# A change to a kernel

A Trainium2 kernel in raw Bass. Each change is traced through the code before it is run; then its result is given, and at the end why.

## The inputs

From the reference program:

~~~python
D_MODEL = 2048
BATCH = 1
SEQ = 256
DEPTH = 1
MIX_WIDTH = D_MODEL
RWKV_WIDTH = MIX_WIDTH // 2
RWKV_HEAD = 64
RWKV_HEADS = RWKV_WIDTH // RWKV_HEAD
DECAY_LORA = 64
AAA_LORA = 64
GATE_LORA = 160
RWKV_LN_EPS = 64e-5
ATT_WIDTH = MIX_WIDTH - RWKV_WIDTH
ATT_HEAD = 128
ATT_HEADS = ATT_WIDTH // ATT_HEAD
ATT_KV_HEADS = 2
IDX_HEADS = 16
IDX_HEAD = 64
TOPK_MAX = 256
Q_BLOCK = 128
ROPE_THETA = 500000.0
N_MEM = 256
CROSS_HEADS = 4
CROSS_HEAD = 128
D_FF = 4 * D_MODEL
NORM_EPS = 1e-5
RWKV_SPLITS = (RWKV_WIDTH, RWKV_WIDTH, RWKV_WIDTH, DECAY_LORA, AAA_LORA, GATE_LORA)
ATT_SPLITS = (ATT_WIDTH, ATT_KV_HEADS * ATT_HEAD, ATT_KV_HEADS * ATT_HEAD,
              IDX_HEADS * IDX_HEAD, IDX_HEAD, IDX_HEADS)
RWKV_COLS = sum(RWKV_SPLITS)
ATT_COLS = sum(ATT_SPLITS)
IN_COLS = RWKV_COLS + ATT_COLS
CHUNK = 64
N_META = 16
HEAD_DIM = 128
SB_HEADS = 8
FOX_HEADS = 8
SB_WIDTH = SB_HEADS * HEAD_DIM
FOX_WIDTH = FOX_HEADS * HEAD_DIM
MIX_WIDTH_2 = SB_WIDTH + FOX_WIDTH
def setup_inputs(seed=0):
    out = dict(first_inputs(seed))
    for name, value in second_inputs(seed + 1).items():
        if name != "x":
            out[name + "_2"] = value
    return out
def setup_inputs(seed=0):
    import zlib
    import numpy as np
    out = dict(_drawn_inputs(seed))
    spreads = {}
    factors = {'lnx_w': 3.428,
     'lnx_b': 3.432,
     'norm_cross': 7.908,
     'norm_mem': 5.568,
     'fox_q_gain_2': 5.643,
     'fox_k_gain_2': 6.148,
     'sb_out_gain_2': 8.11,
     'fox_out_gain_2': 13.262,
     'norm_ffn_2': 7.985}
    for name, (base, spread) in spreads.items():
        noise = np.random.default_rng([zlib.crc32(name.encode()), seed]).standard_normal(out[name].shape)
        drawn = base * np.exp(spread * noise) if base else spread * noise
        out[name] = jnp.asarray(drawn.astype(out[name].dtype))
    for name, factor in factors.items():
        out[name] = (out[name] * factor).astype(out[name].dtype)
    return out
~~~

## The kernel

This version passes the check below. Parts that the changes do not touch are left out, as marked.

~~~python
import numpy as np
import concourse.bass as bass
from concourse import mybir
from concourse.alu_op_type import AluOpType as ALU
from contextlib import ExitStack
FP32 = mybir.dt.float32
I32 = mybir.dt.int32
U32 = mybir.dt.uint32
FP32R = mybir.dt.float32r
ACT = mybir.ActivationFunctionType
AX = mybir.AxisListType.X
P = 128
D = 2048
SEQ = 256
TILES = SEQ // P
META = 16
CTX = META + SEQ
SLABS = D // P
# ... lines 19 to 32 left out
E_HEADS, E_TOP, N_KEYS = 8, 16, 128
# ... lines 34 to 43 left out
CHUNK = 512
SLOTS = 4
SLOT_SLABS = 2
PARTS = 4
AHEAD = 3
# ... lines 49 to 55 left out
    def __init__(self, name, w, k, col0, widths, tok, per_body, lo=META, hi=CTX, row0=0, packed=False, near=False):
# ... lines 57 to 59 left out
        self.lo, self.hi, self.packed, self.near = lo, hi, packed, near
        self.tiles = k // (P * SLOT_SLABS)
# ... lines 62 to 73 left out
def lay_out(products):
    turn, slab, used = 0, 0, [0] * 8
    for g in products:
# ... lines 77 to 79 left out
        used = [u + g.uses(b) * g.bodies for b, u in enumerate(used)]
class Chain:
    def __init__(self, eng, sem):
        self.eng, self.sem, self.n = eng, sem, 0
    def __call__(self, ins):
        self.n += 1
        ins.then_inc(self.sem, 1)
        self.eng.wait_ge(self.sem, self.n)
        return self.n
def build(nc, A, out):
    with ExitStack() as ctx:
        sems = {}
        def sem(name):
            if name not in sems:
                sems[name] = ctx.enter_context(nc.semaphore(name))
            return sems[name]
        TOTAL = 53120
        X0 = 14816
        XN, RING = SLABS * CTX, SLOTS * SLOT_SLABS * CHUNK
        BASE = X0 + 2 * XN
# ... lines 100 to 106 stand in the diff
        for name, off, n in (("w_hi", RING, PARTS * CHUNK), ("w_lo", RING + PARTS * CHUNK, PARTS * CHUNK),
                             ("x_hi", X0, XN), ("x_lo", X0 + XN, XN),
                             ("hid_hi", BASE, FF * SEQ // 2 // P), ("hid_lo", BASE + FF * SEQ // 2 // P, FF * SEQ // 2 // P),
                             ("mem_hi", MEM_AT, TILES * D), ("mem_lo", MEM_AT + TILES * D, TILES * D),
                             ("logit_hi", LOGIT_AT, SLABS * HEADS2), ("logit_lo", LOGIT_AT + SLABS * HEADS2, SLABS * HEADS2), ("", TOTAL, 0)):
            if off > place:
                ctx.enter_context(nc.sbuf_tensor(f"space_{place}", [P, off - place], FP32))
            if n:
                parts[off] = ctx.enter_context(nc.sbuf_tensor(name, [P, n], FP32R))
            place = off + n
        ints = ctx.enter_context(nc.sbuf_tensor("ints", [P, 32], I32))
        acc = ctx.enter_context(nc.psum_tensor("acc", [P, 8, CHUNK], FP32))
        top = [0]
        def at(off, *shape):
            n = 1
            for s in shape:
                n *= s
            assert off + n <= TOTAL, (off, n)
            v = zone_all[:, off - BASE:off - BASE + n] if off >= BASE else lasting[:, off:off + n]
            assert off >= BASE or off + n <= BASE
            if len(shape) == 2:
                v = v.rearrange("p (a b) -> p a b", a=shape[0])
            if len(shape) == 3:
                v = v.rearrange("p (a b c) -> p a b c", a=shape[0], b=shape[1])
            return v
        def part_at(off, *shape):
            n = shape[0] * shape[1]
            return parts[off][:, 0:n].rearrange("p (a b) -> p a b", a=shape[0])
# ... lines 135 to 145 left out
        ident = take(P)
# ... lines 147 to 162 left out
        bank = lambda k: acc[:, k, :]
# ... lines 164 to 181 left out
        zone = base
# ... lines 183 to 276 left out
        logit_w = tuple(part_at(LOGIT_AT + n * SLABS * HEADS2, SLABS, HEADS2) for n in range(2))
        assert z <= TOTAL, z
# ... lines 279 to 287 left out
        fox_turned = parts[BASE + FF * SEQ // 2 // P]
        fox_bank = lambda c, t: bank(3 if (c, t) == (1, 1) else 7)
        foxT = tuple(fox_turned[:, n * 8 * SEQ:(n + 1) * 8 * SEQ].rearrange("p (s c) -> p s c", s=8) for n in range(2))
        C_AT, HALF_D = X0 + 1024, D // 2
# ... lines 292 to 294 left out
        subk = at(z, 2 * E_HEADS, P); z += 2 * E_HEADS * P
        z = C_AT + TILES * P * N_KEYS // 2
        subkT = at(z, 2 * E_HEADS, P); z += 2 * E_HEADS * P
        free_row_at = z
        z = C_AT + TILES * P * N_KEYS - 2 * TILES * D - 3472
        best1 = at(z, 2 * E_HEADS, E_TOP)
        split_keys = at(z, 2 * TILES, P)
        z += 2 * E_HEADS * E_TOP
        bestf = at(z, 2 * E_HEADS, E_TOP); z += 2 * E_HEADS * E_TOP
        work1 = at(z, 256); z += 256
        best2 = at(z, TILES, E_HEADS, E_TOP); z += TILES * E_HEADS * E_TOP
        hot = at(z, E_HEADS * E_TOP, E_TOP); z += E_HEADS * E_TOP * E_TOP
        picked = at(z, 3, E_HEADS * E_TOP); z += 3 * E_HEADS * E_TOP
        iota16 = at(z, E_TOP); z += E_TOP
        assert free_row_at + D <= z - 3472
        scores_at = z
        scores = at(z, TILES, 2 * E_HEADS * N_KEYS); z += TILES * 2 * E_HEADS * N_KEYS
        hb_at = z
        hb = at(z, TILES, D); z += TILES * D
        assert z == C_AT + TILES * P * N_KEYS
# ... lines 315 to 318 left out
        assert z <= TOTAL, z
        z = diag_at - 8 - 5 * P
        experts = at(z, TILES, P).bitcast(U32); z += TILES * P
# ... lines 322 to 325 left out
        half_rows_no = at(z, TILES, P).bitcast(U32); z += TILES * P
        coefT = at(z, TILES, P); z += TILES * P
        assert z <= diag_at + 2 * TILES * CTX
        keysT = small[:, 40:552].rearrange("p (k s) -> p k s", k=2 * TILES)
        junk = hot.rearrange("p a b -> p (a b)")
        U_SPOTS = [base + 4096, base + 6144, half_rows_at, half_rows_at + D, free_row_at] + [n * D for n in range(4)]
# ... lines 332 to 358 stand in the diff
            Product("in0", w("w_in"), D, 0, [CHUNK] * 2, True, 2),
            Product("cross_k", w("w_kv_cross"), D, 0, [CHUNK], False, 1, 0, SEQ),
            Product("cross_v", w("w_kv_cross"), D, C_W, [CHUNK], True, 1, 0, SEQ),
# ... lines 362 to 382 left out
        TURNS = sum(g.turns * g.bodies for g in G.values())
        tile_full = [sem(f"tile_full{i}") for i in range(SLOTS)]
        hi_ready, lo_ready = sem("hi_ready"), sem("lo_ready")
        slab_used = sem("slab_used")
        acc_free = [sem(f"acc_free{i}") for i in range(8)]
        def chunk_done(eng, g, c, i=0):
            eng.wait_ge(slab_used, g.slab(i, c, g.slabs - 1) + PARTS + 1)
# ... lines 390 to 404 left out
        s_ss, s_var, s_sd, s_rstd, s_xn = (sem(n) for n in (
            "squares_summed", "variance_ready", "deviation_ready", "scale_ready", "normed_ready"))
        s_xd = sem("normed_second_ready")
        s_tr, s_xh, s_xT = sem("transposed"), sem("x_hi_ready"), sem("xT_ready")
        s_const, s_vec, s_act, s_pool = sem("const_ready"), sem("vector_step"), sem("scalar_step"), sem("pool_step")
        s_gain, s_x, s_mem = sem("gain_rows_loaded"), sem("x_loaded"), sem("mem_loaded")
        s_rows0, s_gt, s_gains, s_pos = sem("gain_rows_cleared"), sem("gains_turned"), sem("gains_ready"), sem("positions_loaded")
# ... lines 412 to 420 left out
        g_pe, g_ve, g_ac = sem("group_products"), sem("group_vector"), sem("group_scalar")
# ... lines 422 to 444 left out
        def loop(eng, n, body, first=0):
            if n == first + 1:
                body(first)
            elif n > first:
                with eng.Fori(first, n) as i:
                    body(i)
        s_shift_k, s_shift_v, s_shift_lora = sem("shifted_k_loaded"), sem("shifted_v_loaded"), sem("shifted_lora_loaded")
        s_shift, s_mixed, s_par, s_lora = sem("shifted_loaded"), sem("mixed"), sem("params_loaded"), sem("lora_loaded")
        s_tanh, s_sig, s_lt, s_lT = sem("tanh_done"), sem("gate_sigmoid"), sem("lora_turned"), sem("loraT_ready")
        s_zd, s_ad, s_gd, s_cd = sem("z_done"), sem("a_done"), sem("g_done"), sem("c_done")
        s_zv, s_av, s_ze, s_ae, s_ld, s_kss, s_ksd = (sem(n) for n in (
            "z_biased", "a_biased", "z_sigmoid", "a_sigmoid", "logd_ready", "kk_summed", "kk_root"))
        s_cp, s_ea, s_en, s_kd, s_ep, s_el, s_gate = (sem(n) for n in (
            "c_before", "exp_before", "exp_minus", "key_scaled", "exp_plus", "elementwise", "gate_copied"))
        s_yr0, s_lnx, s_yv, s_ysd, s_yr, s_out = (sem(n) for n in (
            "y_rooted", "lnx_loaded", "y_var", "y_sd", "y_rwkv", "out_written"))
        a_S, a_sm, a_pr, a_T, a_PT, a_O, a_done = (sem(n) for n in (
# ... lines 462 to 473 left out
        def hooks(first, second, calls, ahead=0):
            found = {first: {}, second: {}}
            for n, f in sorted(calls, key=lambda e: e[0]):
                name, key = places(first, second, n, ahead)
                before = found[name].get(key)
                found[name][key] = f if before is None else (lambda f=f, before=before: (before(), f()))
            return found[first], found[second]
        step_at = lambda k: 3 * k + 1
        s_ang, s_trig, s_rope, s_kturn, s_kT2 = (sem(n) for n in ("angle_ready", "sines_ready", "rotated", "keys_turned", "keyT_ready"))
        s_qturn, s_qT2, s_ix, s_rel, s_acc2 = (sem(n) for n in (
            "queries_turned", "queryT_ready", "index_product", "relu_ready", "index_added"))
        s_meta, s_c2, s_vt, s_vr, s_lg, s_lf0, s_lf1, s_lf2, s_ct, s_cc = (sem(n) for n in (
            "meta_loaded", "const2_ready", "values_turned", "values_read", "logits_done", "logits_biased", "logits_log",
            "cum_ready", "cum_turned", "cum_column"))
        s_lw = sem("logit_weights_split")
        s_fs, s_fp, s_fr, s_fn, s_l, s_mg, s_erow = (sem(n) for n in (
            "fox_squares", "fox_sums", "fox_roots", "fox_normed", "stick_log", "merged_ready", "expert_rows_loaded"))
        s_sk, s_skT, s_sp, s_sc, s_bs, s_be, s_ix0, s_dot, s_gelu, s_hb = (sem(n) for n in (
            "subkeys_turned", "subkeysT_ready", "key_scores_done", "key_scores_read", "best_shifted", "best_exp",
            "experts_ready", "dots_ready", "gelu_done", "hb_ready"))
        s_diag, s_coefs = sem("diagonals_ready"), sem("coefs_ready")
        u_full = [sem(f"u_row_full{n}") for n in range(16)]
        v_full = [sem(f"half_row_full{n}") for n in range(4)]
        s_dotted, s_wpe, s_wdve = sem("u_row_dotted"), sem("half_row_weighed_pe"), sem("half_row_weighed_dve")
# ... lines 498 to 504 stand in the diff
        @block.sync
        def _(sp):
            def load_params():
                chunk_done(sp, G["cross_v"], 0)
                sp.dma_start(w0, A["w_decay0"][0].partition_broadcast(P)).then_inc(s_par, 16)
                for n, name in enumerate(("a0", "k_k", "k_a")):
                    sp.dma_start(params[:, n], A[name][0].partition_broadcast(P)).then_inc(s_par, 16)
            def stream(g):
                rows = g.w.rearrange("(s p) n -> p s n", p=P)
                def body(i):
                    for c in range(g.per_body):
# ... lines 516 to 518 left out
                        for j in range(g.tiles):
                            slot = g.tile(i, c, j)[0]
                            if g.slab0 or c or j >= SLOTS:
                                sp.wait_ge(lo_ready, g.slab(i, c, SLOT_SLABS * (j + 1 - SLOTS)))
                            cols = bass.ds(i * (g.per_body * CHUNK) + g.col0 + c * CHUNK, width)
                            r0 = g.row0 // P + SLOT_SLABS * j
                            sp.dma_start(ring[:, slot, :, 0:width], rows[:, r0:r0 + SLOT_SLABS, cols]
                                         ).then_inc(tile_full[slot], 16)
                loop(sp, g.bodies, body)
            for t in range(TILES):
                sp.dma_start(h[:, t], A["x"][0, t * P:(t + 1) * P, :]).then_inc(s_x, 16)
            sp.wait_ge(s_rows0, 1)
            for row, rows, name in GAIN_ROWS:
                sp.dma_start(gain_rows[row:row + rows], A[name][0].rearrange("(s p) -> s p", p=P)).then_inc(s_gain, 16)
            sp.dma_start(gain_rows[BIAS_ROW:BIAS_ROW + 1, 0:HEADS2], A["b_forget_2"]).then_inc(s_gain, 16)
            for g in G.values():
                stream(g)
# ... lines 536 to 553 stand in the diff
                sp.dma_start(out[0, t * P:(t + 1) * P, cols], h[:, t, cols]).then_inc(s_out, 16)
            sp.wait_ge(s_out, 16 * 4 * TILES)
        @block.gpsimd
        def _(pool):
# ... lines 558 to 565 left out
            def rests(*names, after={}):
                for name in names:
                    g = G[name]
                    def body(i):
                        for c in range(g.per_body):
                            width = g.widths[c]
                            for s in range(g.slabs):
                                slot, k = g.tile(i, c, s // SLOT_SLABS)[0], s % PARTS
                                pool.wait_ge(hi_ready, g.slab(i, c, s) + 1)
                                pool.tensor_tensor(w_lo[:, k, 0:width], ring[:, slot, s % SLOT_SLABS, 0:width],
                                                   w_hi[:, k, 0:width].bitcast(FP32), ALU.subtract).then_inc(lo_ready, 1)
# ... lines 577 to 661 left out
            pool.wait_ge(lo_ready, G["mix"].slab(0, 0, 0))
# ... lines 663 to 665 left out
            pool.dma_start(w_logit, A["w_in_2"][0].rearrange("(s p) n -> p s n", p=P)[:, :, 7 * W2:C_IN]).then_inc(s_meta, 16)
# ... lines 667 to 669 left out
            pool.wait_ge(s_meta, 16)
            step(pool.tensor_copy(logit_w[0], w_logit))
            TT(logit_w[1], w_logit, logit_w[0].bitcast(FP32), ALU.subtract).then_inc(s_lw, 1)
            rests("fox_kv", "fox_q", "sb_k", "sb_q", "sb_v", "fox_gate", "out2_fox", "out2_sb")
# ... lines 674 to 684 stand in the diff
                    out=u_rows[b], out_offset=None, in_=A["peer_u_2"][0],
                    in_offset=bass.IndirectOffsetOnAxis(ap=experts[:, t, j:j + 1], axis=0)
                ).then_inc(u_full[U_SEM[q]], 16)
            v_halves = A["peer_v_2"][0].rearrange("e (c d) -> (e c) d", c=2)
            def gather_v(q):
# ... lines 690 to 695 stand in the diff
                    pool.wait_ge(s_dotted, 4)
                pool.indirect_dma_start(
                    out=half_rows[b], out_offset=None, in_=v_halves,
                    in_offset=bass.IndirectOffsetOnAxis(ap=half_rows_no[:, t, j:j + 1], axis=0)
                ).then_inc(v_full[b], 16)
            early = ((2, 15), (3, 2), (3, 5), (3, 8), (3, 11))
            rests("query", after={at_: lambda q=q: gather_u(q) for q, at_ in enumerate(early)})
            pool.wait_ge(lo_ready, G["query"].slab(0, 3, SLABS - 1) + 1)
# ... lines 704 to 706 left out
            for q in range(7, U_SLOTS):
                if q == 13:
                    pool.wait_ge(s_sp, 4)
# ... lines 710 to 723 stand in the diff
            def norm_start(name, src, rows=P, xn=xn):
                act.activation(xn[0:rows, 0], src(0), ACT.Square, accum_out=ssum[0:rows, 0:1]).then_inc(s_ss, 1)
            def norm_finish(name, src, rows=P, xn=xn):
                tiles = norm_tiles[name]
                act.wait_ge(s_var, norm_no[name] + 1)
                act.activation(rstd[0:rows, 0:tiles], var[0:rows, 0:tiles], ACT.Sqrt).then_inc(s_sd, 1)
                act.wait_ge(s_rstd, norm_no[name] + 1)
                act.activation(xn[0:rows, 0], src(0), ACT.Copy, scale=var[0:rows, 0:1]).then_inc(s_xn, 1)
# ... lines 732 to 734 left out
            def hi(g, i, c, s, width=None):
                width = width or g.widths[min(c, len(g.widths) - 1)]
                slot, turn = g.tile(i, c, s // SLOT_SLABS)
                if s % SLOT_SLABS == 0:
                    act.wait_ge(tile_full[slot], 16 * turn)
                act.wait_ge(slab_used, g.slab(i, c, s) + 1)
                act.activation(w_hi[:, s % PARTS, 0:width], ring[:, slot, s % SLOT_SLABS, 0:width], ACT.Copy).then_inc(hi_ready, 1)
            def round_and_read(g, read=lambda i, c: None, before_last=None, between={}, rounded=AHEAD, at_first={}):
                def chunk(i, c, last, hooks, done=AHEAD):
                    for s in range(done, g.slabs):
# ... lines 745 to 764 left out
                last_hooks, done = (between, AHEAD) if g.bodies > 1 else ({**at_first, **between}, rounded)
                for c in range(g.per_body):
                    chunk(g.bodies - 1, c, c == g.per_body - 1, last_hooks, done if c == 0 else AHEAD)
            def quick_norm(name, g, xn, gain, junk, src=lambda t: h[:, t], twice=False):
# ... lines 769 to 779 left out
                def scale(k):
                    cols = slice(k * CHUNK, (k + 1) * CHUNK)
                    act.activation(xn[:, 0, cols], src(0)[:, cols], ACT.Copy, scale=var[:, col:col + 1]).then_inc(s_xn, 1)
# ... lines 783 to 799 left out
            def round_turned(name, dst, gain, rows=P, tiles=TILES, slabs=SLABS, off=META, some=None, slab0=0, quarter=None):
                for t in some or range(tiles):
                    for k in range(slabs // 4) if quarter is None else (quarter,):
# ... lines 803 to 806 left out
                        if gain is None:
                            act.activation(dst[:, 4 * k:4 * k + 4, cols], src, ACT.Copy).then_inc(s_xh, 1)
# ... lines 809 to 820 left out
            act.dma_start(posi, A["positions"][0].rearrange("(t p) -> p t", p=P), allow_slow_non_contiguous=True).then_inc(s_pos, 16)
# ... lines 822 to 825 left out
            act.activation(small[:, 389:392], bank(0)[:, 112:115], ACT.Copy).then_inc(s_gains, 1)
# ... lines 827 to 831 left out
            for t in range(TILES):
                act.dma_start(mem[:, t], A["mem"][0, t * P:(t + 1) * P, :]).then_inc(s_mem, 16)
# ... lines 834 to 841 left out
            def read_ck(i, c):
                chunk_done(act, G["cross_k"], 0)
                for f in range(4):
                    act.activation(ckT[:, f], bank(f)[:, 0:SEQ], ACT.Copy).then_inc(acc_free[f], 1)
# ... lines 846 to 853 left out
            def load_mu(dst, col, done):
                act.dma_start(dst, A["rwkv_mu"][0, col:col + R_W].partition_broadcast(P)).then_inc(done, 16)
            def shift(dst, col, n, reads, done):
                for k in range(4):
                    act.wait_ge(acc_free[k], g.used0[k] + 1 + sum(k // 2 == c % 2 for c in range(reads)))
                for t in range(TILES):
                    for a, b in ((0, 112), (112, P - 1)):
                        act.dma_start(dst[a + 1:b + 1, t], p[a:b, t, col:col + n]).then_inc(done, 16)
# ... lines 862 to 1036 left out
            def read_values(v, v_meta, n, n0, b):
# ... lines 1038 to 1040 left out
                act.activation(dst, acc[0:rows, b:b + 2].rearrange("p a c -> p (a c)"), ACT.Copy).then_inc(s_vr, 1)
            def read_half_values(e):
# ... lines 1043 to 1045 left out
                act.activation(sv[:, n, cols] if n < TILES else sv_meta[0:META, cols], bank(7)[0:rows], ACT.Copy).then_inc(s_vr, 1)
# ... lines 1047 to 1085 left out
            def two_blocks(m):
# ... lines 1087 to 1090 left out
                act.activation(probT2[:, m % 2, P:P + n], two_bank(m)[:, P:P + n], ACT.Copy).then_inc(a_PT, 1)
# ... lines 1092 to 1137 left out
            act.dma_start(gain_row, A["norm_ffn_2"][0].partition_broadcast(P)).then_inc(s_erow, 16)
            act.dma_start(subk, A["peer_sub_keys_2"][0].rearrange("h q n c -> n (h q) c")).then_inc(s_erow, 16)
            def read_subkeys():
                for k in range(4):
                    act.wait_ge(s_sk, k + 1)
                    act.activation(subkT[:, 4 * k:4 * k + 4], bank(4 + k).rearrange("p (j c) -> p j c", j=4), ACT.Copy).then_inc(s_skT, 1)
            round_and_read(G["out2_sb"], between={(2, 5): read_subkeys})
            first_hooks = quick_norm("ffn", G["query"], xn3, 6, xn3[:, 0, 0:CHUNK])
            def read_scores(c):
                act.wait_ge(s_sp, c + 1)
                b = 4 * (c % 2)
                act.activation(scores[:, :, c * CHUNK:(c + 1) * CHUNK], acc[:, b:b + TILES], ACT.Copy).then_inc(s_sc, 1)
# ... lines 1150 to 1152 left out
            def exp_gates(hx):
                act.wait_ge(s_bs, hx + 1)
                part = coef[:, hx // 2, half_slice(hx)]
                act.activation(part, part, ACT.Exp).then_inc(s_be, 1)
            def gelu_dots(hx):
                act.wait_ge(s_dot, hx + 1)
                part = dots[:, hx // 2, half_slice(hx)]
                act.activation(part, part, ACT.Gelu).then_inc(s_gelu, 1)
            def diagonal(q):
                if q >= 4:
                    act.wait_ge(s_wpe, q - 4 + 1)
                act.activation(diag[:, q % 4], ident, ACT.Copy, scale=coef[:, 0, q:q + 1]).then_inc(s_diag, 1)
            def one_hots(g):
                if g >= 2:
                    act.wait_ge(s_dense, g - 1)
                for n in range(4):
                    s_ = 4 * g + n
                    for k in range(2):
                        last = act.activation(hot_of(g, k)[:, n], key_no, ACT.Abs, scale=-1.0, bias=keysT[:, k, s_:s_ + 1])
                step(last)
                step(act.activation(one_hot[:, g % 2], one_hot[:, g % 2], ACT.Relu, scale=-1.0, bias=1.0))
                for n in range(4):
                    s_ = 4 * g + n
                    last = act.activation(hot_of(g, 1)[:, n], hot_of(g, 1)[:, n], ACT.Copy, scale=coefT[:, 0, s_:s_ + 1])
# ... lines 1177 to 1222 stand in the diff
            TT, TS, STT, RED = dve.tensor_tensor, dve.tensor_scalar, dve.scalar_tensor_tensor, dve.tensor_reduce
            def norm_scale(name, eps, rows=P, width=D, src=None, xn=xn, normed=None):
                tiles = norm_tiles[name]
                if src:
                    dve.drain()
                    dve.tensor_tensor_reduce(out=xn[:, 1], in0=src(1), in1=src(1), scale=1.0, scalar=0.0, op0=ALU.mult,
                                             op1=ALU.add, accum_out=ssum[:, 1:2]).then_inc(s_ss, 1)
                dve.wait_ge(s_ss, sums0[name] + tiles)
                TS(var[0:rows, 0:tiles], ssum[0:rows, 0:tiles], 1.0 / width, eps, ALU.mult, ALU.add).then_inc(s_var, 1)
                dve.wait_ge(s_sd, norm_no[name] + 1)
                dve.reciprocal(var[0:rows, 0:tiles], rstd[0:rows, 0:tiles]).then_inc(s_rstd, 1)
                if src:
                    dve.wait_ge(s_rstd, norm_no[name] + 1)
                    TS((xn if normed is None else normed)[:, 1], src(1), var[:, 1:2], None, ALU.mult).then_inc(s_xd, 1)
            def rest_turned(name, dst, gain, rows=P, tiles=TILES, slabs=SLABS, off=META, slab0=0):
                for t in range(tiles):
                    for k in range(slabs // 4):
# ... lines 1240 to 1243 left out
                        hi, lo = (x[:, 4 * k:4 * k + 4, cols] for x in dst)
# ... lines 1245 to 1276 left out
            TS(ang, rot2, -PI, PI, ALU.max, ALU.min).then_inc(s_ang, 1)
            dve.tensor_copy(turns_f, cos_ang).then_inc(s_ang, 1)
            def rests_between(name, between):
                g = G[name]
                dve.wait_ge(lo_ready, g.slab(0, 0, 0))
                for c in range(g.per_body):
                    width = g.widths[c]
                    for s in range(g.slabs):
                        slot, k = g.tile(0, c, s // SLOT_SLABS)[0], s % PARTS
                        dve.wait_ge(hi_ready, g.slab(0, c, s) + 1)
                        TT(w_lo[:, k, 0:width], ring[:, slot, s % SLOT_SLABS, 0:width],
                           w_hi[:, k, 0:width].bitcast(FP32), ALU.subtract).then_inc(lo_ready, 1)
# ... lines 1289 to 1292 left out
            def mix(k, t, prev, mu, col, n, done=None, count=16 * 6):
                cur = p[:, t, col:col + n]
                if k == 0:
                    if t == 0:
                        dve.wait_ge(done, count)
# ... lines 1298 to 1351 left out
            def decay_before(t):
                dve.wait_ge(s_cd, t + 1)
                TT(z_gate[t], decay_sum(t), logd[t], ALU.subtract).then_inc(s_cp, 1)
# ... lines 1355 to 1505 left out
            def add_and_sum(g, junk, after={}, gain=None):
                for n in range(D // CHUNK):
# ... lines 1508 to 1518 left out
                    if gain is not None:
# ... lines 1520 to 1525 left out
                        first = TT(part[0], part[0], row, ALU.mult)
# ... lines 1527 to 1538 left out
            def quick_norm(name, eps, xn, gain, twice=False):
# ... lines 1540 to 1554 left out
                for k in range(4):
                    for t in range(TILES):
# ... lines 1557 to 1559 left out
                        hi, lo = (x[:, 4 * k:4 * k + 4, META + t * P:META + (t + 1) * P] for x in xT)
# ... lines 1561 to 1653 left out
            def two_finish(m):
                sb, t, hd = two_of(m)
                first = (0 if sb else W2) + hd * P
                dst = merged[:, t, first:first + P]
                dve.wait_ge(a_O, m + 1)
                if not sb:
                    step(dve.reciprocal(pinv[:, m % 4, 0:1], psums[:, m % 4, 0:1]))
                    TS(dst, two_out(m), pinv[:, m % 4, 0:1], None, ALU.mult).then_inc(a_done, 1)
# ... lines 1662 to 1676 left out
            def rest_fox(c, t):
                dve.wait_ge(s_xh, g0["fox"] + 2 * c + t + 1)
                src = fox_bank(c, t).rearrange("p (s c) -> p s c", s=4)
                hi, lo = (x[:, 4 * c:4 * c + 4, t * P:(t + 1) * P] for x in foxT)
# ... lines 1681 to 1708 left out
            for t in range(TILES):
                TS(merged[:, t, 0:W2], merged[:, t, 0:W2], var[:, t:t + 1], None, ALU.mult).then_inc(s_mg, 1)
# ... lines 1711 to 1722 left out
            hi, lo = picked[:, 1].bitcast(U32), picked[:, 2].bitcast(U32)
# ... lines 1724 to 1738 left out
            def choose(t, c):
                hs, ks, js = slice(2 * c, 2 * c + 2), slice(4 * c, 4 * c + 4), slice(2 * c * E_TOP, 2 * (c + 1) * E_TOP)
                shape = [P, 2, E_TOP, E_TOP]
                rows = hot[:, js]
                cand = rows.rearrange("p (h a) b -> p h a b", h=2)
                flat = rows.rearrange("p a b -> p (a b)")
                for k in range(4 * c, 4 * c + 4):
                    best16(best1[:, k], i1[:, k], scores[:, t, k * N_KEYS:(k + 1) * N_KEYS])
                step(TT(cand, pair[:, hs, 0].unsqueeze(3).to_broadcast(shape), pair[:, hs, 1].unsqueeze(2).to_broadcast(shape), ALU.add))
                for e in range(2):
                    j = (2 * c + e) * E_TOP
                    best16(best2[:, t, 2 * c + e], jn[:, j:j + E_TOP], flat[:, e * 256:(e + 1) * 256])
                ins = TT(cw(t)[:, hs], best2[:, t, hs], best2[:, t, hs, 0:1].to_broadcast([P, 2, E_TOP]), ALU.subtract)
                if c % 2:
                    ins.then_inc(s_bs, 1)
                TS(hi[:, js], jn[:, js], 4, None, ALU.logical_shift_right)
                TS(lo[:, js], jn[:, js], 15, None, ALU.bitwise_and)
                step(dve.tensor_copy(bestf[:, ks], i1[:, ks]))
                step(dve.tensor_copy(picked[:, 1:3, js], picked[:, 1:3, js].bitcast(U32)))
                for q_ in range(2):
                    at_ = picked[:, 1 + q_, js].rearrange("p (h k) -> p h k", h=2).unsqueeze(3).to_broadcast(shape)
                    step(TT(cand, at_, iota16.unsqueeze(1).unsqueeze(1).to_broadcast(shape), ALU.is_equal))
                    step(TT(cand, cand, lists[:, hs, q_].unsqueeze(2).to_broadcast(shape), ALU.mult))
                    step(RED(picked[:, 1 + q_, js], rows, AX, ALU.add))
# ... lines 1763 to 1774 stand in the diff
                dve.wait_ge(u_full[U_SEM[q]], 16 * (U_USE[q] + 1))
                dve.tensor_tensor_reduce(out=junk, in0=u_rows[b], in1=hb[:, t], scale=1.0, scalar=0.0,
                                         op0=ALU.mult, op1=ALU.add, accum_out=dots[:, t, j:j + 1]).then_inc(s_dotted, 1)
                dve.drain()
# ... lines 1779 to 1784 left out
            def coefs(hx):
# ... lines 1786 to 1789 left out
                dve.nop().then_inc(s_coefs, 1)
            def one_hots(g):
                dve.wait_ge(s_dense, g - 1)
                for n in range(4):
                    s_ = 4 * (g - GROUPS // TILES) + n
                    TS(hot_of(g, 0)[:, n], key_no, keysT[:, 2, s_:s_ + 1], None, ALU.is_equal)
                    last = TS(hot_of(g, 1)[:, n], key_no, keysT[:, 3, s_:s_ + 1], coefT[:, 1, s_:s_ + 1], ALU.is_equal, ALU.mult)
# ... lines 1797 to 1811 stand in the diff
                if q % HALF_ROWS == HALF_ROWS - 1:
                    dve.nop().then_inc(s_dot, 1)
                if q in CHOOSE_AFTER:
                    t, c = CHOOSE_AFTER[q]
# ... lines 1816 to 1842 stand in the diff
        @block.tensor
        def _(pe):
            for k in range(8):
                pe.sem_inc(acc_free[k], 1)
            pe.sem_inc(slab_used, PARTS)
            def product(g, x, before={}, at_first={}):
                def body(i, before=before):
                    for c in range(g.per_body):
# ... lines 1851 to 1858 left out
                        for s in range(g.slabs):
                            if s and (c, s) in before:
                                before[c, s]()
                            pe.wait_ge(lo_ready, g.slab(i, c, s) + 1)
# ... lines 1863 to 1879 left out
                            last.then_inc(slab_used, 1)
# ... lines 1881 to 1924 left out
            pe.transpose(bank(0)[:, 0:P], gain_rows, ident).then_inc(s_gt, 1)
# ... lines 1926 to 1983 left out
            for n, (t, q) in enumerate(PAIRS):
                def own_cols(x, u, j):
                    first = (q + u) * 256 + j * 64
# ... lines 1987 to 2009 left out
                for u in range(2):
# ... lines 2011 to 2013 left out
                    for b, src in enumerate((key_t, beta_t, p[:, :, R_W:2 * R_W], p[:, :, 0:R_W])):
                        for hp in range(2):
                            first = (q + u) * 256 + hp * P
# ... lines 2017 to 2304 left out
            def turn_fox(c, t):
# ... lines 2306 to 2312 left out
                for j in range(4):
                    first = W2 + (4 * c + j) * P
# ... lines 2315 to 2364 left out
            def weigh_half_row(q):
                pe.wait_ge(s_diag, q + 1)
                pe.wait_ge(v_full[q % 4], 16 * (q // 4 + 1))
                for c in range(2):
                    last = pe.matmul(bank(4 + c), diag[:, q % 4], half_rows[q % 4][:, c * CHUNK:(c + 1) * CHUNK],
                                     start=q == 0, stop=q == V_EARLY - 1)
                last.then_inc(s_wpe, 1)
            def turn_coefs(t):
                pe.wait_ge(s_coefs, 2 * t + 2)
                if t:
                    pe.wait_ge(s_denseR, GROUPS // TILES)
                pe.transpose(bank(7)[:, 0:P], coef[:, t], ident).then_inc(s_coefT, 1)
            def dense_group(g):
                pe.wait_ge(s_hot, g + 1)
                if g >= 2:
                    pe.wait_ge(s_denseR, g - 1)
# ... lines 2381 to 2413 stand in the diff
    nc = bacc.Bacc("TRN2", target_bir_lowering=False, num_devices=1)
    arrays, dram = {}, {}
    for name, value in inputs.items():
# ... lines 2417 to 2423 left out
~~~

## The check

Each version is built for the chip and then run in the instruction-level simulator with its race detector on. The run must end, and the outputs must be finite and agree with the reference within bounds. A version can fail by a data race, a semaphore race, a deadlock, NaN or inf, wrong values, a read of memory that it has not written, or a refusal by the build. The simulator fills memory that was never written with NaN and refuses most reads of bytes that still belong to an earlier tile.

## Change 1, to the kernel above

~~~diff
--- before.py
+++ after.py
@@ -100,7 +100,7 @@
         MEM_AT = BASE + TILES * IN_COLS + 2 * C_HEADS * SEQ + TILES * D
         with nc.sbuf_tensor("lasting", [P, BASE], FP32) as lasting, nc.sbuf_tensor("zone", [P, TOTAL - BASE], FP32) as zone_all:
             pass
-        with nc.sbuf_tensor("before_dense", [P, X0 + 1024], FP32), nc.sbuf_tensor("dense", [P, TILES * P * N_KEYS], FP32) as dense_all:
+        with nc.sbuf_tensor("before_dense", [P, X0 + 1024], FP32), nc.sbuf_tensor("dense0", [P, P * N_KEYS], FP32) as dense0, nc.sbuf_tensor("dense1", [P, P * N_KEYS], FP32) as dense1:
             pass
         LOGIT_AT = BASE + 26688
         parts, place = {}, 0
@@ -332,27 +332,31 @@
         U_SPOTS += [X0 + n * D for n in range(4)] + [C_AT + TILES * P * N_KEYS // 2, base, base + D]
         U_SPOTS += [scores_at, scores_at + D, hb_at]
         u_rows = [at(spot, D) for spot in U_SPOTS]
-        FIRST_TILE, SECOND_TILE = (5, 7, 8, 13, 4, 6, 0, 1, 9, 10, 11, 12, 14, 15), (5, 7, 8, 13, 4, 16, 17, 18)
+        FIRST_TILE, SECOND_TILE = (5, 7, 8, 13, 4, 6, 0, 1, 9, 10, 11, 12, 14, 15), (5, 7, 8, 13, 4, 16, 18)
         U_SLOTS = TILES * P
-        U_BUF = [q if q < 16 else FIRST_TILE[(q - 16) % 14] if q < P else SECOND_TILE[(q - P) % 8] for q in range(U_SLOTS)]
+        U_BUF = [q if q < 16 else FIRST_TILE[(q - 16) % 14] if q < P else SECOND_TILE[(q - P) % 7] for q in range(U_SLOTS)]
         U_SEM = [b if b < 16 else b - 7 for b in U_BUF]
         U_USE = [U_SEM[:q].count(U_SEM[q]) for q in range(U_SLOTS)]
         U_BEFORE = [max([k for k in range(q) if U_SEM[k] == U_SEM[q]], default=None) for q in range(U_SLOTS)]
         half_rows = [at(half_rows_at + n * HALF_D, HALF_D) for n in range(4)]
-        V_EARLY = 96
-        V_AFTER = {80 + k: k for k in range(64)} | {150 + 2 * k: 64 + k for k in range(V_EARLY - 64)}
-        CHOOSE_AFTER = {40: (0, 2), 64: (0, 3), 88: (1, 0), 104: (1, 1), 118: (1, 2), 126: (1, 3)}
+        V_EARLY = 72
+        V_AFTER = {80 + k: k for k in range(V_EARLY)}
+        CHOICES = [(0, 0), (0, 1), (1, 0), (0, 2), (0, 3), (1, 1), (1, 2), (1, 3)]
+        CHOSEN = {choice: n + 1 for n, choice in enumerate(CHOICES)}
+        CHOOSE_AFTER = dict(zip((32, 56, 140, 168, 198), CHOICES[3:]))
         COEFS_AFTER = {66: 0, 129: 1, 220: 2, 255: 3}
         HALF_ROWS = P // 2
         half_slice = lambda hx: slice(hx % 2 * HALF_ROWS, (hx % 2 + 1) * HALF_ROWS)
-        dense = dense_all.rearrange("p (t i) -> p t i", i=N_KEYS)
+        dense = [x.rearrange("p (i s) -> p i s", s=P) for x in (dense0, dense1)]
         GROUPS = TILES * P // 4
         one_hot = at(D, 2, 2 * 4 * P)
         hot_of = lambda g, k: one_hot[:, g % 2, k * 4 * P:(k + 1) * 4 * P].rearrange("p (n c) -> p n c", n=4)
-        v_raw = at(0, 4, HALF_D)
-        v_hi, v_lo = (part_at(RING + n * PARTS * CHUNK, 2, HALF_D) for n in range(2))
-        dense_now = parts[X0][:, 0:1024].rearrange("p (k s t) -> p k s t", k=2, s=2)
-        BY_DVE = 768
+        V_SPOTS = [X0, 0, HALF_D, 2 * D, 5 * HALF_D, 3 * D, 7 * HALF_D]
+        ALONE_BEFORE, ALONE_BESIDE = 36, 11
+        ALONE = ALONE_BEFORE + ALONE_BESIDE
+        V_LOADS = [(i, (0,)) for i in range(ALONE)] + [(i, (1,)) for i in range(ALONE)] + [(i, (0, 1)) for i in range(ALONE, N_KEYS)]
+        spot_of = lambda n: (n - ALONE_BEFORE) % len(V_SPOTS)
+        v_tile = lambda n: half_rows[n % 4] if n < ALONE_BEFORE else at(V_SPOTS[spot_of(n)], HALF_D)
         G = {}
         w = lambda n: A[n][0]
         for g in (
@@ -498,7 +502,9 @@
         s_keys, s_keysT, s_keysR, s_coefT, s_coefR = (sem(n) for n in (
             "keys_split", "key_columns_turned", "key_columns_ready", "coef_turned", "coef_columns_ready"))
         s_hot, s_dense, s_denseR = sem("one_hots_ready"), sem("dense_product"), sem("dense_read")
-        s_vlo_dve = sem("v_low_ready_dve")
+        v_used = lambda n: PARTS + V_SLAB + n + 1
+        v_landed = lambda n: (tile_full[n % 4], 16 * (TURNS + n // 4 + 1))
+        half_landed = lambda q: 16 * (q // 4 + 1)
         V_SLAB = G["query"].slab(0, 3, SLABS - 1) + 1
         s_hm, s_hid, s_fin, s_fgain = sem("meta_rows_loaded"), sem("hidden_ready"), sem("final_norm"), sem("final_gain_loaded")
         block = ctx.enter_context(nc.Block())
@@ -536,18 +542,21 @@
                 if g.name == "in":
                     sp.wait_ge(s_gd, TILES)
                     sp.dma_start(bonus_row, A["r_k"][0].rearrange("h n -> (h n)").partition_broadcast(P)).then_inc(s_par, 16)
-            for i in range(N_KEYS):
-                if i == 0:
+            for n, (i, tiles) in enumerate(V_LOADS):
+                if n == 0:
+                    sp.wait_ge(s_wpe, V_EARLY)
+                if n == ALONE_BEFORE:
                     sp.wait_ge(s_dot, 2 * TILES)
-                if i == 2:
-                    sp.wait_ge(s_dense, GROUPS)
-                if i >= 4:
-                    sp.wait_ge(s_vlo_dve, i - 3)
-                    sp.wait_ge(lo_ready, V_SLAB + i - 3)
-                sp.dma_start(v_raw[:, i % 4], A["peer_v_2"][0][i * P:(i + 1) * P, 0:HALF_D]).then_inc(tile_full[i % 4], 16)
-            for n, (t, c) in enumerate([(1, 2), (1, 3), (0, 2), (0, 3), (0, 0), (0, 1), (1, 0), (1, 1)]):
+                if 4 <= n < ALONE_BEFORE:
+                    sp.wait_ge(slab_used, v_used(n - 4))
+                elif n >= ALONE_BEFORE + len(V_SPOTS):
+                    sp.wait_ge(slab_used, v_used(n - len(V_SPOTS)))
+                if n >= 4:
+                    sp.wait_ge(*v_landed(n - 4))
+                sp.dma_start(v_tile(n), A["peer_v_2"][0][i * P:(i + 1) * P, 0:HALF_D]).then_inc(v_landed(n)[0], 16)
+            for n, (t, c) in enumerate([(0, 2), (0, 3), (1, 2), (1, 3), (0, 0), (0, 1), (1, 0), (1, 1)]):
                 cols = slice(c * CHUNK, (c + 1) * CHUNK)
-                if n < 2:
+                if n < 4:
                     sp.wait_ge(s_wdve, U_SLOTS - V_EARLY)
                 else:
                     sp.wait_ge(s_hb, TILES + n - 1)
@@ -674,11 +683,11 @@
             def gather_u(q):
                 t, j, b = q // P, q % P, U_BUF[q]
                 if j % 32 == 0:
-                    pool.wait_ge(s_ix0, q // 32 + 1)
+                    pool.wait_ge(s_ix0, CHOSEN[t, j // 32])
                 if U_USE[q]:
                     pool.wait_ge(s_dotted, U_BEFORE[q] + 1)
-                if b in (16, 17):
-                    pool.wait_ge(s_ix0, 4 * TILES)
+                if b == 16:
+                    pool.wait_ge(s_ix0, CHOSEN[0, 3])
                 elif b == 18:
                     pool.wait_ge(s_dot, 2)
                 pool.indirect_dma_start(
@@ -690,6 +699,8 @@
                 t, j, b = q // P, q % P, q % 4
                 if q >= V_EARLY + 4:
                     pool.wait_ge(s_wdve, q - 4 - V_EARLY + 1)
+                elif q >= V_EARLY:
+                    pool.wait_ge(slab_used, v_used(ALONE_BEFORE - 4 + q - V_EARLY))
                 elif q >= 4:
                     pool.wait_ge(s_wpe, q - 4 + 1)
                 else:
@@ -710,14 +721,8 @@
                 gather_u(q)
                 if q in V_AFTER:
                     gather_v(V_AFTER[q])
-            done = V_EARLY
-            for i in range(N_KEYS):
-                while done < min(U_SLOTS, V_EARLY + 4 + (i * (U_SLOTS - V_EARLY - 4)) // (N_KEYS - 4)):
-                    gather_v(done)
-                    done += 1
-                pool.wait_ge(hi_ready, V_SLAB + i + 1)
-                pool.tensor_tensor(v_lo[:, i % 2, BY_DVE:], v_raw[:, i % 4, BY_DVE:], v_hi[:, i % 2, BY_DVE:].bitcast(FP32),
-                                   ALU.subtract).then_inc(lo_ready, 1)
+            for q in range(V_EARLY, U_SLOTS):
+                gather_v(q)
         @block.scalar
         def _(act):
             step = Chain(act, s_act)
@@ -1177,46 +1182,41 @@
                 last.then_inc(s_hot, 1)
             def read_dense(g):
                 act.wait_ge(s_dense, g + 1)
-                act.activation(dense[:, 4 * g:4 * g + 4], bank(6 + g % 2).rearrange("p (n c) -> p n c", n=4), ACT.Copy).then_inc(s_denseR, 1)
+                act.activation(dense[g // 32][:, :, 4 * (g % 32):4 * (g % 32) + 4], bank(6 + g % 2).rearrange("p (n c) -> p c n", n=4), ACT.Copy).then_inc(s_denseR, 1)
             def read_coefs(t):
                 act.wait_ge(s_coefT, t + 1)
                 act.activation(coefT[:, t], bank(7)[:, 0:P], ACT.Copy).then_inc(s_coefR, 1)
                 act.wait_ge(s_coefR, t + 1)
+            def read_keys(t):
+                act.wait_ge(s_keysT, t + 1)
+                act.activation(keysT[:, 2 * t:2 * t + 2].rearrange("p k s -> p (k s)"), bank(6)[:, 0:2 * P], ACT.Copy).then_inc(s_keysR, 1)
+                act.wait_ge(s_keysR, t + 1)
             exp_gates(0)
             gelu_dots(0)
             exp_gates(1)
             act.wait_ge(s_coefs, 1)
             for q in range(48):
                 diagonal(q)
+            gelu_dots(1)
+            for q in range(48, V_EARLY):
+                if q == P // 2:
+                    act.wait_ge(s_coefs, 2)
+                diagonal(q)
             exp_gates(2)
-            exp_gates(3)
-            gelu_dots(1)
-            for q in range(48, 64):
-                diagonal(q)
-            act.wait_ge(s_keysT, 1)
-            act.activation(keysT.rearrange("p k s -> p (k s)"), bank(6), ACT.Copy).then_inc(s_keysR, 1)
-            act.wait_ge(s_coefs, 2)
-            act.wait_ge(s_keysR, 1)
+            read_keys(0)
             read_coefs(0)
             for g in range(GROUPS // TILES):
                 one_hots(g)
                 if g:
                     read_dense(g - 1)
-                if 64 + g < V_EARLY:
-                    diagonal(64 + g)
             read_dense(GROUPS // TILES - 1)
+            exp_gates(3)
             gelu_dots(2)
+            read_keys(1)
             gelu_dots(3)
             read_coefs(1)
             for g in range(GROUPS // TILES, GROUPS):
                 read_dense(g)
-            act.wait_ge(s_denseR, GROUPS)
-            for i in range(N_KEYS):
-                act.wait_ge(tile_full[i % 4], 16 * (TURNS + i // 4 + 1))
-                if i >= 2:
-                    act.wait_ge(slab_used, PARTS + V_SLAB + i - 1)
-                act.activation(v_hi[:, i % 2], v_raw[:, i % 4], ACT.Copy)
-                act.activation(dense_now[:, 0, i % 2], dense[:, :, i], ACT.Copy).then_inc(hi_ready, 1)
         @block.vector
         def _(dve):
             step = Chain(dve, s_vec)
@@ -1763,12 +1763,11 @@
                 step(TS(picked[:, 0, js], picked[:, 2, js], 2.0, 1.0, ALU.mult, ALU.add))
                 STT(half_rows_no[:, t, js], picked[:, 1, js], 2.0 * N_KEYS, picked[:, 0, js], ALU.mult, ALU.add)
                 STT(experts[:, t, js], picked[:, 1, js], float(N_KEYS), picked[:, 2, js], ALU.mult, ALU.add).then_inc(s_ix0, 1)
-                dve.wait_ge(s_ix0, 4 * t + c + 1)
-            def split_experts():
-                for t in range(TILES):
-                    TS(hi, experts[:, t], 7, None, ALU.logical_shift_right)
-                    step(TS(lo, experts[:, t], N_KEYS - 1, None, ALU.bitwise_and))
-                    step(dve.tensor_copy(split_keys[:, 2 * t:2 * t + 2], picked[:, 1:3].bitcast(U32)))
+                dve.wait_ge(s_ix0, CHOSEN[t, c])
+            def split_experts(t):
+                TS(hi, experts[:, t], 7, None, ALU.logical_shift_right)
+                step(TS(lo, experts[:, t], N_KEYS - 1, None, ALU.bitwise_and))
+                step(dve.tensor_copy(split_keys[:, 2 * t:2 * t + 2], picked[:, 1:3].bitcast(U32)))
                 dve.nop().then_inc(s_keys, 1)
             def dot_product(q):
                 t, j, b = q // P, q % P, U_BUF[q]
@@ -1797,15 +1796,15 @@
                 last.then_inc(s_hot, 1)
             def weigh_half_row(q):
                 t, j, b = q // P, q % P, q % 4
-                dve.wait_ge(v_full[b], 16 * (q // 4 + 1))
+                dve.wait_ge(v_full[b], half_landed(q))
                 STT(h[:, t, HALF_D:], half_rows[b], coef[:, t, j:j + 1], h[:, t, HALF_D:], ALU.mult, ALU.add).then_inc(s_wdve, 1)
                 dve.drain()
             def add_bank(t, c, b):
                 cols = h[:, t, c * CHUNK:(c + 1) * CHUNK]
                 TT(cols, bank(b), cols, ALU.add).then_inc(s_hb, 1)
-            for c in range(2):
+            for t, c in CHOICES[:3]:
                 dve.wait_ge(s_sc, c + 1)
-                choose(0, c)
+                choose(t, c)
             dve.wait_ge(lo_ready, G["query"].slab(0, 3, SLABS - 1) + 1)
             for q in range(U_SLOTS):
                 dot_product(q)
@@ -1816,27 +1815,21 @@
                     if t == 0:
                         dve.wait_ge(s_sc, c + 1)
                     choose(t, c)
-                    if (t, c) == (1, 3):
-                        split_experts()
+                    if c == 3:
+                        split_experts(t)
                 if q in COEFS_AFTER:
                     coefs(COEFS_AFTER[q])
-            dve.wait_ge(s_keysR, 1)
+            dve.wait_ge(s_keysR, 2)
             dve.wait_ge(s_coefR, 2)
             for g in range(GROUPS // TILES, GROUPS):
                 one_hots(g)
-            done = V_EARLY
-            for i in range(N_KEYS):
-                dve.wait_ge(hi_ready, V_SLAB + i + 1)
-                TT(v_lo[:, i % 2, 0:BY_DVE], v_raw[:, i % 4, 0:BY_DVE], v_hi[:, i % 2, 0:BY_DVE].bitcast(FP32), ALU.subtract)
-                TT(dense_now[:, 1, i % 2], dense[:, :, i], dense_now[:, 0, i % 2].bitcast(FP32), ALU.subtract).then_inc(s_vlo_dve, 1)
-                while done < V_EARLY + ((i + 1) * (U_SLOTS - V_EARLY)) // N_KEYS:
-                    weigh_half_row(done)
-                    done += 1
-            dve.wait_ge(s_diag, V_EARLY)
             dve.wait_ge(s_wpe, V_EARLY)
             for c in range(2):
                 add_bank(0, 2 + c, 4 + c)
-            dve.wait_ge(slab_used, PARTS + V_SLAB + N_KEYS)
+                dve.drain()
+            for q in range(V_EARLY, U_SLOTS):
+                weigh_half_row(q)
+            dve.wait_ge(slab_used, v_used(len(V_LOADS) - 1))
             for t in range(TILES):
                 for c in range(2):
                     add_bank(t, c, 2 * t + c)
@@ -2381,33 +2374,39 @@
                 for n in range(4):
                     last = pe.matmul(bank(6 + g % 2)[:, n * P:(n + 1) * P], hot_of(g, 1)[:, n], hot_of(g, 0)[:, n], start=True, stop=True)
                 last.then_inc(s_dense, 1)
-            for q in range(64):
+            def turn_keys(t):
+                pe.wait_ge(s_keys, t + 1)
+                if t:
+                    pe.wait_ge(s_denseR, GROUPS // TILES)
+                for k in range(2):
+                    last = pe.transpose(bank(6)[:, k * P:(k + 1) * P], split_keys[:, 2 * t + k], ident)
+                last.then_inc(s_keysT, 1)
+            def v_product(n):
+                i, tiles = V_LOADS[n]
+                pe.wait_ge(*v_landed(n))
+                for t in tiles:
+                    for c in range(2):
+                        last = pe.matmul(bank(2 * t + c), dense[t][:, i], v_tile(n)[:, c * CHUNK:(c + 1) * CHUNK],
+                                         start=i == 0, stop=i == N_KEYS - 1)
+                last.then_inc(slab_used, 1)
+            for q in range(V_EARLY):
                 weigh_half_row(q)
-            pe.wait_ge(s_keys, 1)
-            for k in range(2 * TILES):
-                last = pe.transpose(bank(6)[:, k * P:(k + 1) * P], split_keys[:, k], ident)
-            last.then_inc(s_keysT, 1)
+            turn_keys(0)
             turn_coefs(0)
             for g in range(GROUPS // TILES):
                 dense_group(g)
-                if 64 + g < V_EARLY:
-                    weigh_half_row(64 + g)
+            pe.wait_ge(s_denseR, GROUPS // TILES)
+            for n in range(ALONE_BEFORE):
+                v_product(n)
+            turn_keys(1)
             turn_coefs(1)
             for g in range(GROUPS // TILES, GROUPS):
                 dense_group(g)
-            def v_tiles(i, first=False, final=False):
-                for k in range(2):
-                    pe.wait_ge(s_vlo_dve, i * 2 + k + 1)
-                    pe.wait_ge(lo_ready, V_SLAB + i * 2 + k + 1)
-                    for n, (cp, vp) in enumerate(((0, v_hi), (1, v_hi), (0, v_lo))):
-                        for t in range(TILES):
-                            for c in range(2):
-                                last = pe.matmul(bank(2 * t + c), dense_now[:, cp, k, t * P:(t + 1) * P], vp[:, k, c * CHUNK:(c + 1) * CHUNK],
-                                                 start=first and k == 0 and n == 0, stop=final and k == 1 and n == 2)
-                    last.then_inc(slab_used, 1)
-            v_tiles(0, first=True)
-            loop(pe, N_KEYS // 2 - 1, v_tiles, 1)
-            v_tiles(N_KEYS // 2 - 1, final=True)
+                if g % 3 == 2 and (g - GROUPS // TILES) // 3 < ALONE_BESIDE:
+                    v_product(ALONE_BEFORE + (g - GROUPS // TILES) // 3)
+            pe.wait_ge(s_denseR, GROUPS)
+            for n in range(ALONE, len(V_LOADS)):
+                v_product(n)
 def kernel(**inputs):
     import concourse.bacc as bacc
     from concourse.bass_utils import run_bass_kernel_spmd
~~~

### Trace

1. The diff, hunk by hunk.
 - `dense_all` (TILES*P*N_KEYS) becomes `dense0` and `dense1` at the same addresses.
 - `SECOND_TILE` loses slot 17. `V_EARLY` goes from 96 to 72. `V_AFTER`, `CHOICES`, `CHOSEN` and `CHOOSE_AFTER` change.
 - `dense` becomes two views `p (i s) -> p i s`. `v_raw`, `v_hi`, `v_lo` and `dense_now` go; `V_SPOTS`, `V_LOADS` and `v_tile` come.
 - `s_vlo_dve` goes; `v_used`, `v_landed` and `half_landed` come.
 - sync: a new load loop, and a new order of the output DMAs.
 - gpsimd: waits in `gather_u` and `gather_v`, and a plain tail.
 - scalar: `read_dense` scatters, `read_keys(t)` is new, the order changes, and the rounding loop goes.
 - vector: `split_experts(t)` per tile, the choice order, and the tail.
 - tensor: `turn_keys`, `v_product`, and plain FP32 matmuls.

2. Layout. P*N_KEYS = 16384 floats. `dense0` covers C_AT = 15840 to 32224, `dense1` 32224 to 48608. `before_dense` is X0+1024 = 15840 floats. The total equals the old 32768, so no space is added. As FP32, `dense[t][:, i]` is a contiguous [128,128] stationary operand, and `v_tile` slices are FP32 [128,512], one bank. Operands agree in dtype.

3. Numbering of choices. `CHOICES` is (0,0),(0,1),(1,0),(0,2),(0,3),(1,1),(1,2),(1,3), so `CHOSEN` is 1,2,3,4,5,6,7,8. `CHOOSE_AFTER` maps 32, 56, 140, 168, 198 to the last five. Is each choice ready before its gather? Gather 64 needs (0,2), choice 4, made after dot 32. Gather 96 needs (0,3), after dot 56. Gather 128 needs (1,0), made early. Gather 160 needs (1,1), after dot 140; 192 needs (1,2), after dot 168; 224 needs (1,3), after dot 198. Each dot lies below the blocked gather, and the vector engine needs only gathers up to that dot. No cycle by count.

4. Scores. The early (1,0) choice waits nothing itself when the loop reaches `dve.wait_ge(s_sc, c + 1)` with c = 0. `read_scores` copies both tiles, `scores[:, :, c*CHUNK...]`, so `s_sc` of 1 covers (1,0). Later, (0,2) waits 3 and (0,3) waits 4 under `t == 0`; (1,1) follows (0,3). Covered.

5. `u_rows` slots. `U_SEM` maps 16 to 9 and 18 to 11. With `SECOND_TILE` of seven, q=128..134 use 5,7,8,13,4,16,18. First use of 16 is q=133 with `U_USE` nonzero by semaphore 9, so it waits for the previous dot on semaphore 9. Slot 16 is `scores_at`, 2048 floats of `scores`, which holds tile 0's 2048 scores (2*E_HEADS*N_KEYS = 2048). Tile 0's last choice is (0,3), number 5; the wait `CHOSEN[0, 3]` covers it. Slot 17 held tile 1's scores, read until dot 198, and is dropped. Slot 18 is `hb_at`, tile 0 of `hb`, waited by `s_dot` 2, meaning dot 127 done. Gather 134 needs dot 127, which needs only earlier gathers. Good.

6. `split_experts(0)` after choice (0,3) at q=56 uses `hi`, `lo` = picked[:,1], picked[:,2], full rows. At that point `picked` and `jn` may hold (1,0)'s values, but `choose` finishes with `half_rows_no` and `experts` and a wait on `s_ix0`. The later (1,1) writes its own slice of `picked`. Do (1,0)'s results survive? `experts[:, 1, js]` was already written. `i1`, `pair` and `lists` are used within one choice by k or hs. `split_keys[:, 0:2]` sits at the same address as `best1` (both defined at z before the addition): `best1` has 2*E_HEADS*E_TOP = 256 floats, and `split_keys` has 4*128 = 512 floats, spanning `best1` (256) and `bestf` (256).

7. So `split_experts(0)` at q=56 writes `split_keys[:, 0:2]`, floats 0..255 of that region, all of `best1`. Choices (1,1), (1,2) and (1,3) follow at q=140, 168 and 198 and call `best16(best1[:, k], i1[:, k], ...)` for k = 4..7, 8..11 and 12..15, writing floats 64..127, 128..191 and 192..255. Those are the bytes of `split_keys`: plane 0 is floats 0..127, plane 1 is 128..255. Is the reader finished by then? The reader is `turn_keys(0)` on the tensor engine, `pe.transpose(bank(6)..., split_keys[:, 2*t+k], ident)`, which waits `s_keys` 1 and comes after `weigh_half_row` for all 72 rows.

8. When does that transpose run? `weigh_half_row(71)` waits for gather v 71, which `V_AFTER` issues after `gather_u(151)`. `gather_u(151)` waits for the previous user of its buffer. (151-128)%7 = 2, buffer 8; its previous user is q=144, so `s_dotted` must be 145. So dot 144 has been done, and the choice (1,1) at q=140 comes before dot 144 in the vector queue. Hence `best1[:, 4:8]` is overwritten before `turn_keys(0)` can read, on every schedule, if `best1` and `split_keys` share the address as printed.

9. Does the printed code place them together? `best1 = at(z, 2 * E_HEADS, E_TOP)` and then `split_keys = at(z, 2 * TILES, P)` with no change of z between, then `z += 2 * E_HEADS * E_TOP`. Both go through `at` over the same `zone_all`/`lasting` offset. E_HEADS = 8 and E_TOP = 16 give `best1` 256 floats; TILES*2*P = 512. The overlap is certain. In the earlier version `split_experts` ran only after (1,3), the last choice, so `best1` and `bestf` were dead by then.

10. Could a wait before (1,1) hold the vector engine for the transpose? In `choose` the printed waits are on `s_ix0` and the chain of `s_vec`; `dot_product` waits on `u_full`. `s_keysT` is waited only by scalar's `read_keys`, and `s_keysR` by the vector engine only after the dot loop. No wait orders the read after the split against `best16`. Rather, the chain of step 8 orders writes before the read: dot 144 increments `s_dotted`, pool issues gather 151, then gather v 71, `v_full`, then the tensor engine. So the (1,1) overwrite is ordered before the read and gives wrong keys rather than a race.

11. What of (1,2) at q=168 and (1,3) at q=198? They write floats 128..255, plane 1 of `split_keys`. The tensor engine reads after gather v 71 lands and the 72 weighings finish; the vector engine meanwhile goes on to dots 145..168. Nothing orders the transpose of `split_keys[:, 1]` against `best16(best1[:, 8])` at q=168: `gather_u` beyond 151 waits no semaphore of `turn_keys`. Is there any ordering through the scalar engine? `COEFS_AFTER` at 220 feeds `gelu_dots`; 220 lies after 198. So the transpose of plane 1 and the writes of (1,2) and (1,3) are unordered: a data race that the detector reports, unless the time is wide enough that it does not see it; a vector-clock detector reports it regardless.

12. Other places, briefly. Banks 4 and 5 hold the early sums, 6 keys and dense, 7 coefs and dense, 0..3 the value products; `v_product` waits nothing for banks 0..3, but `read_scores` uses 4k banks 0,1,4,5 long before, with scalar's diagonals ordered after it. `read_keys(1)` follows `turn_keys(1)` with `s_denseR` 32. `v_landed` counts per slot: n=4 waits 16*(TURNS+1) before reuse of the semaphore. These close on the printed lines.

13. Weighing. The overwrite by (1,1) is certain in values, but a value error shows only at the end of the run, and finite keys of scores still make finite numbers. The unordered pair of step 11, `split_keys[:, 0:2]` read by the transpose against `best16` writes at q=168 and 198, would stop the run at the access. The forecast is a data race first, with wrong values next in likelihood.

Verdict before the run: it fails with a data race (chance of passing: 4 in 100).

### Result

The version failed with a data race.

~~~text
RaceCondition: Single-core race (core 0)
WRITE(zone) without proper synchronization with prior op READ(zone) which is PE instruction #13054, but this WRITE is only synchronized with PE instructions through #13044.
Prior Instruction I-28732 :  PE Matmult out=[dt.float32@acc_set+3200:[[4096, 128], [1, 128]]] in=[dt.float32@lasting_set+12288:[[23520, 128], [1, 128]], dt.float32@zone_set+13552:[[29600, 128], [1, 128]]] start_tensor_calc=True stop_tensor_calc=True is_transpose=True tile_size=(128, 128) tile_position=(0, 0)  update:S[key_columns_turned]++1
Current Instruction I-14607 : DVE Max out=[dt.float32@zone_set+13552:[[29600, 128], [1, 8]]] in=[dt.float32@zone_set+19968:[[29600, 128], [1, 128]]]  update:S[vector_step]++1
~~~

## Trying a fix

Steps 9 and 11 found this. `split_keys[:, 1]` and `best1[:, 8]` share the message's zone offset 13552; input 19968 is tile 1's `scores` for k = 8, the (1, 2) choice. `split_keys` needs its own 512 floats, which also ends step 8's overwrite.

~~~diff
--- before.py
+++ after.py
@@ -299,5 +299,5 @@
         z = C_AT + TILES * P * N_KEYS - 2 * TILES * D - 3472
         best1 = at(z, 2 * E_HEADS, E_TOP)
-        split_keys = at(z, 2 * TILES, P)
+        split_keys = at(free_row_at + D, 2 * TILES, P)
         z += 2 * E_HEADS * E_TOP
         bestf = at(z, 2 * E_HEADS, E_TOP); z += 2 * E_HEADS * E_TOP
@@ -307,5 +307,5 @@
         picked = at(z, 3, E_HEADS * E_TOP); z += 3 * E_HEADS * E_TOP
         iota16 = at(z, E_TOP); z += E_TOP
-        assert free_row_at + D <= z - 3472
+        assert free_row_at + D + 2 * TILES * P <= z - 3472
         scores_at = z
         scores = at(z, TILES, 2 * E_HEADS * N_KEYS); z += TILES * 2 * E_HEADS * N_KEYS
~~~

The row slot at `free_row_at` ends at 36320 and `best1` starts at 36944, so `split_keys` fits in 36320 to 36832 and no later `choose` writes it. `dense1` covers those bytes, but its first write follows `turn_keys(1)` through `s_dense`. No total or count changes. The risks are a left-out tensor that still lives in the gap, and a second fault in the new tail that the early race hid; the printed counts there close, so passing is likelier. Chance of passing: 77 in 100.

The patched version passed the check.

The run confirms that moving `split_keys` to its own columns ends the reported race and lets the check pass; the patched version was not run on a chip. The patch cures the fault, because no later `best16` writes the keys. It adds no wait and gives up no overlap and no part of the change, only 512 of the 624 columns below `best1`.

## Why change 1 failed

Two names laid on the same bytes are safe only while every later writer is ordered after the other name's last reader; the rule comes from the message and the code. Before the change, `split_experts()` ran only after `(1, 3)`, the last choice, so `best1` was dead. A chip would be harmed: the Trainium skill's overview says engines synchronize only through semaphores, and the overwrite by (1, 1) happens on every schedule.

The trace in hindsight. The forecast was right. Step 11 decided it, with steps 6, 7 and 9: it named the plane 1 transpose against `best16(best1[:, 8])` at q=168, the very pair in the message. Its doubt about the detector is settled by the result.

Step 4 is loose, not wrong, in "The early (1,0) choice waits nothing itself": the loop over `CHOICES[:3]` waits `s_sc` at c + 1, so (1, 0) does wait for 1, a count already met by the wait for 2 before (0, 1).

Step 11 also says "`COEFS_AFTER` at 220 feeds `gelu_dots`"; `gelu_dots` waits `s_dot`, which the vector engine's loop over the dots raises after 63, 127, 191 and 255.

Step 10 leaned on printed waits although lines of `coefs` are left out; the message confirms no order for plane 1. The certain overwrite of plane 0 in steps 8 and 10 recounts correctly. No run tested it alone, and the patched version's move removes it too.

To carry over. When a change makes a buffer's writer run earlier, list every name laid at the same offset and check that each later writer of those bytes is ordered after the buffer's last reader.
